# A change to a kernel

A Trainium2 kernel in Tile for eight cores. Each change is traced through the code before it is run; then its result is given, and at the end why.

## The inputs

From the reference program:

~~~python
D_MODEL = 1024
BATCH = 1
SEQ = 1024
DEPTH = 1
DEC_BATCH = 1
DEC_SEQ = 4096
PAST_LEN = 128
HEAD_DIM = 64
N_HEADS = 8
KV_HEADS = 2
GROUP = N_HEADS // KV_HEADS
D_ATTN = N_HEADS * HEAD_DIM
D_KV = KV_HEADS * HEAD_DIM
D_CONV = D_MODEL // 2
CONV_GROUPS = 8
D_MIX = D_ATTN + D_CONV
WINDOW = 128
BLOCK = 128
KEY_SPAN = BLOCK + 2 * WINDOW
CONV_K = 31
CONV_PAD = (CONV_K - 1) // 2
PROJ_WIDTH = D_ATTN + 2 * D_KV + D_ATTN + 2 * D_CONV + D_CONV
SPLITS = (D_ATTN, D_ATTN + D_KV, D_ATTN + 2 * D_KV, 2 * D_ATTN + 2 * D_KV,
          2 * D_ATTN + 2 * D_KV + 2 * D_CONV)
EPS = 1e-6
NEG = -1e30
kernel_name = "hymba_swa_conformer_encoder"
_drawn_inputs = setup_float32
def setup_float32(seed: int = 0) -> dict:
    key = jax.random.key(0)
    ks = jax.random.split(key, 12)
    f32 = jnp.float32
    x_prompt = jax.random.normal(ks[0], (BATCH, SEQ, D_MODEL), f32)
    x_sample = jax.random.normal(ks[1], (DEC_BATCH, DEC_SEQ, D_MODEL), f32)
    norm_g = 1.0 + 0.02 * jax.random.normal(ks[2], (DEPTH, D_MODEL), f32)
    w_in = jax.random.normal(ks[3], (DEPTH, D_MODEL, PROJ_WIDTH), f32) * D_MODEL ** -0.5
    attn_sink = 0.5 * jax.random.normal(ks[4], (DEPTH, N_HEADS), f32)
    dw_w = jax.random.normal(ks[5], (DEPTH, CONV_K, D_CONV), f32) * CONV_K ** -0.5
    dw_b = 0.02 * jax.random.normal(ks[6], (DEPTH, D_CONV), f32)
    conv_ln_g = 1.0 + 0.02 * jax.random.normal(ks[7], (DEPTH, D_CONV), f32)
    conv_ln_b = 0.02 * jax.random.normal(ks[8], (DEPTH, D_CONV), f32)
    w_out = jax.random.normal(ks[9], (DEPTH, D_MIX, D_MODEL), f32) * D_MIX ** -0.5
    final_g = 1.0 + 0.02 * jax.random.normal(ks[10], (D_MODEL,), f32)
    return {"x_prompt": x_prompt, "x_sample": x_sample, "norm_g": norm_g, "w_in": w_in,
            "attn_sink": attn_sink, "dw_w": dw_w, "dw_b": dw_b, "conv_ln_g": conv_ln_g,
            "conv_ln_b": conv_ln_b, "w_out": w_out, "final_g": final_g}
def setup_float32(seed=0):
    import zlib
    import numpy as np
    out = dict(_drawn_inputs(seed))
    spreads = {}
    factors = {'norm_g': 6.787,
     'attn_sink': 8.0,
     'dw_b': 18.662,
     'conv_ln_g': 34.932,
     'conv_ln_b': 35.617,
     'final_g': 8.497}
    for name, (base, spread) in spreads.items():
        noise = np.random.default_rng([zlib.crc32(name.encode()), seed]).standard_normal(out[name].shape)
        drawn = base * np.exp(spread * noise) if base else spread * noise
        out[name] = __import__('jax').numpy.asarray(drawn.astype(out[name].dtype))
    for name, factor in factors.items():
        out[name] = (out[name] * factor).astype(out[name].dtype)
    return out
def setup_inputs():
    return {k: jnp.asarray(v).astype(jnp.bfloat16) for k, v in setup_float32(0).items()}
~~~

## The kernel

This version passes the check below.

~~~python
import numpy as np
from concourse import bass, mybir
from concourse.libnrt import PhysicalAddress
from concourse.replica_groups import get_dma_mask_from_physical, logical_to_physical_core_id
BF = mybir.dt.bfloat16
F32 = mybir.dt.float32
ACT = mybir.ActivationFunctionType
ALU = mybir.AluOpType
D = 1024
NB = 5
T = NB * 128
EPS = 1e-6
SEG = (0, 544)
PADT = 704
GROUPS = [list(range(8))]
def input_shard_spec():
    ax = ("core_a", "core_b", "hbm")
    return {"x_prompt": (None, ax, None), "x_sample": (None, ax, None)}
def _tables():
    q = np.arange(128)[:, None]
    j = np.arange(384)[None, :]
    dist = np.abs(q - j + 128)
    far = np.where(dist <= 128, dist, 1e33).astype(np.float32)
    stack = (np.arange(128)[:, None] % 32 == np.arange(32)[None, :]).astype(np.float32)
    ident = np.eye(128, dtype=np.float32)
    edge = np.zeros((8, 2), np.float32)
    edge[0, 0] = 1e33
    edge[7, 1] = 1e33
    return ident, far, stack, edge
def kernel(tc, ins, outs):
    nc = tc.nc
    V, G, A, PE, SP = nc.vector, nc.gpsimd, nc.scalar, nc.tensor, nc.sync
    ident_np, far_np, stack_np, edge_np = _tables()
    ident_d = nc.inline_tensor(ident_np, "k_ident")
    far_d = nc.inline_tensor(far_np, "k_far")
    stack_d = nc.inline_tensor(stack_np, "k_stack")
    edge_d = nc.inline_tensor(edge_np, "k_edge")
    w_in = ins["w_in"][0]
    w_out_d = ins["w_out"][0]
    pid = nc.partition_id()
    from contextlib import ExitStack
    from itertools import chain, repeat
    with ExitStack() as top:
        a = top.enter_context(tc.sbuf_pool(name="a", bufs=1))
        ov = top.enter_context(tc.sbuf_pool(name="ov", bufs=1))
        wk = top.enter_context(tc.sbuf_pool(name="wk", bufs=2))
        psum = top.enter_context(tc.psum_pool(name="ps", bufs=2))
        top.enter_context(tc.manual_schedule(engines={nc.gpsimd.engine}))
        x = a.tile([128, NB, D], BF, name="x")
        mixT = a.tile([128, 8, T], BF, name="mixT")
        w_out = a.tile([128, 8, D], BF, name="w_out")
        fg = a.tile([128, D], BF, name="fg")
        ident = a.tile([128, 128], BF, name="ident")
        mhalf = a.tile([128, 8], F32, name="mhalf")
        gate = a.tile([128, 8, T], BF, name="gate")
        qT = a.tile([128, 4, T], BF, name="qT")
        kv = a.tile([128, 2, 9, 128], BF, name="kv")
        def over(shape, dt, name, offset):
            return ov.tile(shape, dt, name=name, offset=offset)
        h2 = over([128, 4, PADT], BF, "h2", 97792)
        hT = over([128, 8, T], BF, "hT", 75264)
        identf = over([128, 128], F32, "identf", 74752)
        kvr = over([128, 10, 768], BF, "kvr", 54272)
        her = over([128, 10, 256], BF, "her", 16384)
        V.memset(mixT[:, 0, 0:512], 0.0)
        dw = over([32, 512], BF, "dw", 72704)
        V.memset(dw[:], 0.0)
        A.dma_start(out=identf[:], in_=ident_d[:, :])
        ng = a.tile([128, 8], BF, name="ng")
        G.dma_start(out=ng[:], in_=ins["norm_g"][0].rearrange("(k p) -> p k", p=128))
        for tb in range(4):
            SP.dma_start(out=x[:, tb, :], in_=ins["x_sample"][0, tb * 128:(tb + 1) * 128, :])
        SP.dma_start(out=x[:, 4, :], in_=ins["x_prompt"][0])
        w = {}
        offs = {"kv": (512, 256, 16384), "u": (1280, 1024, 0), "ga": (768, 512, 37888), "q": (0, 512, 21504),
                "gc": (2304, 512, 46080)}
        for name, (c0, n, off) in offs.items():
            w[name] = over([128, 8, n], BF, "w_" + name, off)
        pieces = [("u", 512, 512, 2), ("u", 0, 512, 2), ("ga", 0, 512, 4),
                  ("gc", 0, 512, 8)]
        SP.dma_start(out=w["kv"][:], in_=w_in[:, 512:768].rearrange("(k p) n -> p k n", p=128))
        for k in (0, 4):
            SP.dma_start(out=w["q"][:, k:k + 4, :], in_=w_in[k * 128:(k + 4) * 128, 0:512].rearrange("(k p) n -> p k n", p=128))
        far = over([128, 384], F32, "far", 69632)
        SP.dma_start(out=far[:], in_=far_d[:, :])
        SP.dma_start(out=dw[0:31, :], in_=ins["dw_w"][0])
        prm = a.tile([128, 3, 4], BF, name="prm")
        for i, nm in enumerate(("dw_b", "conv_ln_g", "conv_ln_b")):
            SP.dma_start(out=prm[:, i, :], in_=ins[nm][0].rearrange("(b p) -> p b", p=128))
        sinkb = a.tile([128, 8], BF, name="sinkb")
        SP.dma_start(out=sinkb[:], in_=ins["attn_sink"][0:1, :].broadcast_to([128, 8]))
        stackf = a.tile([128, 32], F32, name="stackf")
        SP.dma_start(out=stackf[:], in_=stack_d[:, :])
        for name, h, m, kk in pieces:
            c0 = offs[name][0]
            for k in range(0, 8, kk):
                SP.dma_start(out=w[name][:, k:k + kk, h:h + m],
                             in_=w_in[k * 128:(k + kk) * 128, c0 + h:c0 + h + m].rearrange("(k p) n -> p k n", p=128))
        SP.dma_start(out=w_out[:], in_=w_out_d.rearrange("(k p) n -> p k n", p=128))
        V.memset(mhalf[:], -0.5)
        for s in (0, 9):
            V.memset(kvr[:, s, :], 0.0)
        V.memset(h2[:, :, 542:544], 0.0)
        V.memset(h2[:, :, 702:704], 0.0)
        he = a.tile([128, 4, 4, 16], BF, name="he")
        V.memset(he[:], 0.0)
        onesm = a.tile([128, 128], BF, name="onesm")
        V.memset(onesm[:], 1.0 / 512)
        ones1 = a.tile([128, 128], BF, name="ones1")
        V.memset(ones1[:], 1.0)
        V.tensor_copy(ident[:], identf[:])
        ident4 = a.tile([128, 128], BF, name="ident4")
        V.tensor_scalar(ident4[:], identf[:], 4.0, None, ALU.mult)
        ngf = a.tile([128, 8], F32, name="ngf")
        V.tensor_copy(ngf[:], ng[:])
        ss = a.tile([128, NB], F32, name="ss")
        rr = a.tile([128, NB], F32, name="rr")
        kp = psum.tile([128, 512], F32, name="kp", tag="s", bufs=3)
        vp = psum.tile([128, 512], F32, name="vp", tag="s", bufs=3)
        kvp = psum.tile([128, 2, 128], F32, name="kvp", tag="s", bufs=3)
        xn, tp = {}, {}
        def square(tb):
            junk = wk.tile([128, D], BF, name="junk", tag="t1")
            A.activation(junk[:], x[:, tb, :], ACT.Square, scale=1.0 / 32, accum_out=ss[:, tb:tb + 1])
            G.tensor_scalar(ss[:, tb:tb + 1], ss[:, tb:tb + 1], EPS, 0.0, ALU.add, ALU.add)
            G.tensor_tensor(rr[:, tb:tb + 1], ss[:, tb:tb + 1], mhalf[:, 0:1], ALU.pow)
        def normed(tb):
            xn[tb] = wk.tile([128, D], BF, name="xn", tag="t2")
            V.tensor_scalar(xn[tb][:], x[:, tb, :], rr[:, tb:tb + 1], None, ALU.mult)
            tp[tb] = psum.tile([128, 8, 128], BF, name="tp", tag="t")
            for k in range(8):
                PE.transpose(tp[tb][:, k, :], xn[tb][:, k * 128:(k + 1) * 128], ident[:])
        def moved(tb):
            tok = slice(tb * 128, (tb + 1) * 128)
            n = 8 if tb < 2 else 5
            V.tensor_tensor(hT[:, 0:n, tok], tp[tb][:, 0:n, :], ngf[:, 0:n].unsqueeze(2).broadcast_to([128, n, 128]),
                            ALU.mult)
            for k in range(n, 8):
                A.mul(hT[:, k, tok], tp[tb][:, k, :], ngf[:, k:k + 1])
        def keys(tb):
            tok = slice(tb * 128, (tb + 1) * 128)
            ko = kp[:, tok] if tb < 4 else kvp[:, 0, :]
            vo = vp[:, tok] if tb < 4 else kvp[:, 1, :]
            for k in range(8):
                PE.matmul(ko, w["kv"][:, k, 0:128], hT[:, k, tok], start=k == 0, stop=k == 7)
            for k in range(8):
                PE.matmul(vo, hT[:, k, tok], w["kv"][:, k, 128:256], start=k == 0, stop=k == 7)
        dve_order = ExitStack()
        dve_order.enter_context(tc.manual_schedule(engines={nc.vector.engine}))
        with tc.manual_schedule(engines={nc.tensor.engine}):
            for tb in range(NB):
                square(tb)
            warm = psum.tile([128, 512], F32, name="warm", tag="p", bufs=1)
            for _ in range(9):
                PE.matmul(warm[:], mixT[:, 0, 0:128], mixT[:, 0, 0:512], start=True, stop=True)
            normed(0)
            PE.matmul(warm[:], mixT[:, 0, 0:128], mixT[:, 0, 0:512], start=True, stop=True)
            normed(1)
            for _ in range(2):
                PE.matmul(warm[:], mixT[:, 0, 0:128], mixT[:, 0, 0:512], start=True, stop=True)
            for tb in range(NB):
                moved(tb)
                if tb + 2 < NB:
                    normed(tb + 2)
                keys(tb)
        wq2 = over([128, 8, 4, 2, 64], BF, "wq2", 29696)
        for g in range(2):
            V.tensor_copy(wq2[:, :, :, g, :], w["q"][:, :, g * 256:(g + 1) * 256].rearrange("p k (i n) -> p k i n", i=4))
        A.copy(kv[:, 0, 1:5, :].rearrange("p b t -> p (b t)"), kp[:])
        A.copy(kv[:, 1, 1:5, :].rearrange("p b t -> p (b t)"), vp[:])
        A.copy(kv[:, :, 7, :], kvp[:])
        kve = a.tile([128, 2, 3, 128], BF, name="kve")
        for e, s in enumerate((7, 4, 1)):
            V.tensor_copy(kve[:, :, e, :], kv[:, :, s, :])
        edge = a.tile([128, 2], F32, name="edge")
        G.dma_start(out=edge[:], in_=edge_d[bass.ds(pid, 1), :].broadcast_to([128, 2]))
        G.dma_start(out=fg[:], in_=ins["final_g"][None, :].broadcast_to([128, D]))
        bias = [over([128, 8, 384], BF, "bias0", 85504), over([128, 8, 384], BF, "bias1", 91648),
                over([128, 8, 384], BF, "bias2", 103424), over([128, 8, 384], BF, "bias3", 109568)]
        def build_bias(v):
            fv = far
            if v:
                fv = over([128, 384], F32, "farv%d" % v, 71168)
                G.tensor_copy(fv[:], far[:])
                if v & 1:
                    G.tensor_scalar(fv[:, 0:128], far[:, 0:128], edge[:, 0:1], 0.0, ALU.add, ALU.add)
                if v & 2:
                    G.tensor_scalar(fv[:, 256:384], far[:, 256:384], edge[:, 1:2], 0.0, ALU.add, ALU.add)
            for h in range(8):
                G.tensor_scalar(bias[v][:, h, :], fv[:], -(2.0 ** -(h + 1)), 0.0, ALU.mult, ALU.add)
        build_bias(0)
        with tc.collective(replica_groups=GROUPS, shared_outs=[kvr[:]], sems=1) as cc:
            inc = cc.remote_dma_broadcast_einops(kvr[:, 1:9, :], kve[:].rearrange("p a b c -> p (a b c)"),
                                                 remote_sem=cc.sems[0], repeat="R p f -> S p R f")
            cc.wait_inc(cc.sems[0], inc, acquire=[kvr[:]])
        prmf = a.tile([128, 3, 4], F32, name="prmf")
        hprm = a.tile([128, 3, 4], F32, name="hprm")
        sink = a.tile([128, 8], F32, name="sink")
        nsink = a.tile([128, 8], F32, name="nsink")
        stack = a.tile([128, 32], BF, name="stack")
        wst = a.tile([128, 16, 8], BF, name="wst")
        wc = a.tile([128, 128, 32], BF, name="wc")
        def params():
            V.tensor_copy(prmf[:], prm[:])
            V.tensor_scalar(hprm[:], prm[:], 0.5, None, ALU.mult)
            V.tensor_copy(sink[:], sinkb[:])
            V.tensor_scalar(nsink[:], sinkb[:], -1.0, None, ALU.mult)
            V.tensor_copy(stack[:], stackf[:])
            dwT = over([32, 16, 32], BF, "dwT", 73728)
            V.transpose(dwT[:].rearrange("p a b -> p (a b)"), dw[:])
            for j in range(4):
                V.tensor_scalar(wst[32 * j:32 * j + 32, :, :], dwT[:, :, j::4], 0.5, None, ALU.mult)
        def build_wc():
            G.tensor_tensor(wc[:], stack[:].unsqueeze(1).broadcast_to([128, 128, 32]),
                            wst[:].rearrange("p a k -> p (a k)").unsqueeze(2).broadcast_to([128, 128, 32]), ALU.mult)
        def banks(tags):
            while True:
                yield from tags
        def proj(wt, c0, big, small, late=False):
            for k in range(8):
                lhsT = wt[:, k, c0:c0 + 128]
                PE.matmul(big, lhsT, hT[:, k, 0:512], start=k == 0, stop=k == 7)
                if not late:
                    PE.matmul(small, lhsT, hT[:, k, 512:640], start=k == 0, stop=k == 7)
                yield
            if late:
                for k in range(8):
                    PE.matmul(small, wt[:, k, c0:c0 + 128], hT[:, k, 512:640], start=k == 0, stop=k == 7)
                yield
        BUFS = {"m": 2, "p": 1, "s": 3, "t": 2}
        def bank(tag):
            return psum.tile([128, 512], F32, name="bk_" + tag, tag=tag, bufs=BUFS[tag])
        def gates(nm, tags):
            o = 0 if nm == "ga" else 4
            for i in range(4):
                pb = bank(next(tags))
                for k in range(8):
                    PE.matmul(pb[:], w[nm][:, k, i * 128:(i + 1) * 128], hT[:, k, 0:512], start=k == 0, stop=k == 7)
                    yield
                tg = wk.tile([128, 512], BF, name="tg")
                A.activation(tg[:], pb[:], ACT.Tanh, scale=0.5)
                V.scalar_tensor_tensor(gate[:, o + i, 0:512], tg[:], 1.0, pb[:], ALU.add, ALU.mult)
            pp = bank("p")
            for i in range(4):
                for k in range(8):
                    PE.matmul(pp[:, i * 128:(i + 1) * 128], w[nm][:, k, i * 128:(i + 1) * 128], hT[:, k, 512:640],
                              start=k == 0, stop=k == 7)
                    if k % 4 == 3:
                        yield
            tg = wk.tile([128, 512], BF, name="tg")
            A.activation(tg[:], pp[:], ACT.Tanh, scale=0.5)
            V.scalar_tensor_tensor(gate[:, o:o + 4, 512:640], tg[:].rearrange("p (i t) -> p i t", i=4), 1.0,
                                   pp[:].rearrange("p (i t) -> p i t", i=4), ALU.add, ALU.mult)
        def drain(gen):
            for _ in gen:
                pass
        params()
        dve_order.close()
        def queries():
            qp = bank("p")
            for i in range(4):
                qb = bank("m")
                yield from proj(wq2[:].rearrange("p k i g n -> p k (i g n)"), i * 128, qb[:], qp[:, i * 128:(i + 1) * 128])
                A.mul(qT[:, i, 0:512], qb[:], 0.125)
            A.mul(qT[:, :, 512:640], qp[:].rearrange("p (i t) -> p i t", i=4), 0.125)
        done, ungated = set(), []
        bias_of = (bias[1], bias[0], bias[0], bias[2], bias[3])
        def attention(tb, fill):
            bt = bias_of[tb]
            fill = iter(fill) if isinstance(fill, tuple) else repeat(fill)
            s0 = tb if tb < 4 else 6
            tok = slice(tb * 128, (tb + 1) * 128)
            nm_ = wk.tile([128, 8], F32, name="nm_")
            sm = wk.tile([128, 8], F32, name="sm")
            av = wk.tile([128, 8, 64], F32, name="av", bufs=1)
            def scores(i):
                ps = []
                for g in range(2):
                    sp_ = psum.tile([128, 384], F32, name="sp_", tag="s", bufs=3)
                    PE.matmul(sp_[:], qT[64 * g:64 * g + 64, i, tok],
                              kv[64 * g:64 * g + 64, 0, s0:s0 + 3, :].rearrange("p a t -> p (a t)"),
                              start=True, stop=True)
                    ps.append(sp_)
                out = []
                for g in range(2):
                    h = 4 * g + i
                    V.tensor_tensor_reduce(ps[g][:], ps[g][:], bt[:, h, :], -1.0, nsink[:, h:h + 1],
                                           ALU.add, ALU.min, nm_[:, h:h + 1])
                    p = wk.tile([128, 384], BF, name="p", bufs=4)
                    A.activation(p[:], ps[g][:], ACT.Exp, bias=nm_[:, h:h + 1], scale=-1.0, accum_out=sm[:, h:h + 1])
                    out.append(p)
                return out
            nxt = scores(0)
            yield next(fill)
            for i in range(4):
                cur = nxt
                if i < 3:
                    nxt = scores(i + 1)
                yield next(fill)
                ptv = psum.tile([128, 512], F32, name="ptv", tag="t", bufs=2)
                pt = ptv[:].bitcast(BF)
                for g in range(2):
                    for kb in range(3):
                        c = (g * 3 + kb) * 128
                        PE.transpose(pt[:, c:c + 128], cur[g][:, kb * 128:(kb + 1) * 128], ident[:])
                pts = wk.tile([128, 2, 3, 128], BF, name="pts")
                (V.tensor_copy if i % 2 else A.copy)(pts[:].rearrange("p g k t -> p (g k t)"), pt[:, 0:768])
                yield next(fill)
                if i == 3:
                    es = wk.tile([128, 8], F32, name="es")
                    V.tensor_tensor(es[:], nm_[:], sink[:], ALU.add)
                    A.activation(es[:], es[:], ACT.Exp)
                    den = wk.tile([128, 8], F32, name="den")
                    V.tensor_tensor(den[:], es[:], sm[:], ALU.add)
                    V.tensor_scalar(den[:], den[:], 0.5, None, ALU.mult)
                    rd = wk.tile([128, 8], F32, name="rd")
                    V.reciprocal(rd[:], den[:])
                for g in range(2):
                    for kb in range(3):
                        PE.matmul(ptv[:, 384 + 64 * g:448 + 64 * g], pts[:, g, kb, :],
                                  kv[:, 1, s0 + kb, 64 * g:64 * g + 64], start=kb == 0, stop=kb == 2)
                A.copy(av[:, i::4, :], ptv[:, 384:512].rearrange("p (g d) -> p g d", g=2))
            ao = wk.tile([128, 8, 64], BF, name="ao")
            V.tensor_tensor(ao[:], av[:], rd[:].unsqueeze(2).broadcast_to([128, 8, 64]), ALU.mult)
            yield 2 * next(fill)
            aoT = psum.tile([128, 4, 128], BF, name="aoT", tag="t", bufs=2)
            for i in range(4):
                PE.transpose(aoT[:, i, :], ao[:].rearrange("p h d -> p (h d)")[:, i * 128:(i + 1) * 128], ident[:])
            if "ga" in done:
                V.tensor_tensor(mixT[:, 0:4, tok], aoT[:], gate[:, 0:4, tok], ALU.mult)
            else:
                V.tensor_copy(mixT[:, 0:4, tok], aoT[:])
                ungated.append(tok)
        hc = over([128, 4, T], BF, "hc", 97792)
        def conv_mm(pb, b, k, c):
            for q in range(4):
                PE.matmul(pb(slice(32 * q, 32 * q + 32)), wc[:, (4 * b + q) * 8 + k, :], st[:, b, q, c[0] + 4 * k:c[1] + 4 * k],
                          start=k == 0, stop=k == 7, tile_position=(0, 32 * q))
        def conv_a():
            for b in range(4):
                pb = bank("m")
                for k in range(8):
                    conv_mm(lambda r: pb[r, 0:384], b, k, (0, 384))
                    yield
                A.activation(hc[:, b, 0:384], pb[:, 0:384], ACT.Identity, bias=prmf[:, 0, b:b + 1])
        def conv_b():
            for b in range(4):
                pb = bank("m")
                for o, c in ((0, 384), (128, 544)):
                    for k in range(8):
                        conv_mm(lambda r: pb[r, o:o + 128], b, k, (c, c + 128))
                        if k % 2:
                            yield
                A.activation(hc[:, b, 384:640], pb[:, 0:256], ACT.Identity, bias=prmf[:, 0, b:b + 1])
        rbs = a.tile([128, T], BF, name="rbs")
        def conv_norm(c0, c1, waits):
            n = c1 - c0
            for _ in range(waits[0]):
                yield
            pn = bank("p")
            for b in range(4):
                PE.matmul(pn[:, 0:n], onesm[:], hc[:, b, c0:c1], start=b == 0, stop=b == 3)
            sq = over([128, 4, n], BF, "sq%d" % c0, 94208 if c0 else 37888)
            for b in range(4):
                V.tensor_tensor(hc[:, b, c0:c1], hc[:, b, c0:c1], pn[:, 0:n], ALU.subtract)
                (A.activation(sq[:, b, :], hc[:, b, c0:c1], ACT.Square) if b % 2 == 0 else
                 G.tensor_tensor(sq[:, b, :], hc[:, b, c0:c1], hc[:, b, c0:c1], ALU.mult))
            for _ in range(waits[1]):
                yield
            nb = n // 128
            for t in range(nb):
                for b in range(4):
                    PE.matmul(pn[:, n + t:n + t + 1], sq[:, b, t * 128:(t + 1) * 128], onesm[:, 0:1],
                              start=b == 0, stop=b == 3)
            ve = wk.tile([128, 8], F32, name="ve")
            V.tensor_scalar(ve[:, 0:nb], pn[:, n:n + nb], EPS, None, ALU.add)
            rs = wk.tile([128, 8], F32, name="rs")
            G.tensor_tensor(rs[:, 0:nb], ve[:, 0:nb], mhalf[:, 0:nb], ALU.pow)
            dg = wk.tile([128, 3, 128], BF, name="dg")
            for t in range(nb):
                V.tensor_scalar(dg[:, t, :], ident[:], rs[:, t:t + 1], None, ALU.mult)
            for _ in range(waits[2]):
                yield
            PE.matmul(pn[:, 0:n], ones1[:], dg[:, 0:nb, :].rearrange("p a t -> p (a t)"), start=True, stop=True)
            A.copy(rbs[:, c0:c1], pn[:, 0:n])
        def conv_out(t0, n):
            z0 = wk.tile([128, 4, n], BF, name="z0", tag="t1")
            tz = wk.tile([128, 4, n], BF, name="tz", tag="t2")
            V.tensor_tensor(z0[:], hc[:, :, t0:t0 + n], rbs[:, t0:t0 + n].unsqueeze(1).broadcast_to([128, 4, n]), ALU.mult)
            for b in range(4):
                A.activation(tz[:, b, :], z0[:, b, :], ACT.Tanh, scale=hprm[:, 1, b:b + 1], bias=hprm[:, 2, b:b + 1])
                V.tensor_scalar(z0[:, b, :], z0[:, b, :], prmf[:, 1, b:b + 1], prmf[:, 2, b:b + 1], ALU.mult, ALU.add)
            for b in (0, 2):
                (G if b else V).tensor_tensor(z0[:, b:b + 2, :], z0[:, b:b + 2, :], gate[:, 4 + b:6 + b, t0:t0 + n], ALU.mult)
                V.scalar_tensor_tensor(mixT[:, 4 + b:6 + b, t0:t0 + n], tz[:, b:b + 2, :], 1.0, z0[:, b:b + 2, :],
                                       ALU.add, ALU.mult)
        ev = {tb: (22528 + 14336 * n, "e%d" % tb) for n, tb in enumerate((1, 2, 0, 3, 4))}
        cnt = [0]
        P2P = (1, 2, 0, 4, 3)
        def along(g, h):
            for _ in g:
                next(h, None)
                yield 1
            drain(h)
        last = ExitStack()
        slots = {}
        def open_last():
            for tb in P2P:
                slots[tb] = over([128, 7, D], BF, ev[tb][1], ev[tb][0])
            slots["cc"] = last.enter_context(tc.collective(replica_groups=GROUPS,
                                                           shared_outs=[slots[tb][:] for tb in P2P], sems=16))
        def send(tb, o):
            every, cc = slots[tb], slots["cc"]
            for arm in tc.SwitchCoreId([mybir.EngineType.Pool], n=128):
                rank = arm.logical % 8
                root = arm.logical - rank
                dst = [logical_to_physical_core_id(root + r, arm.node_id_4) for r in range(8)]
                to = PhysicalAddress.from_phys(dst[0], node_id=arm.node_id_4)
                masks = [get_dma_mask_from_physical(d, dst[0]) for d in dst]
                if rank == 0:
                    cc.wait_entry_barrier(synchronizes=[every[:]])
                for sem, rows in parts(tb):
                    if rank:
                        cc.remote_dma(every[rows, rank - 1, :], o[rows, :], remote_sem=cc.sems[sem], pid=to.pnc,
                                      routing_id=to.rid, dma_engine_mask=masks[rank])
                    else:
                        cc.wait_inc(cc.sems[sem], sum(m.bit_count() for m in masks[1:]), acquire=[every[rows]])
            return every
        def parts(tb):
            at = P2P.index(tb)
            if at < 3:
                return [(4 * at + n, slice(32 * n, 32 * n + 32)) for n in range(4)]
            return [(6 + 2 * at + n, slice(64 * n, 64 * n + 64)) for n in range(2)]
        def output(tb, tg=("m", "m")):
            n_ = cnt[0]
            cnt[0] += 1
            o = over([128, D], BF, "o%d" % tb, 109568 + 2048 * n_ if n_ < 3 else 103424 + 2048 * (n_ - 3))
            s2 = wk.tile([128, 4], F32, name="s2")
            ps = [bank(t) for t in tg]
            for n in range(2):
                PE.matmul(ps[n][:], ident4[:], x[:, tb, n * 512:(n + 1) * 512], start=True, stop=False)
                yield
            for k0 in (0, 4):
                for n in range(2):
                    for k in range(k0, k0 + 4):
                        PE.matmul(ps[n][:], mixT[:, k, tb * 128:(tb + 1) * 128], w_out[:, k, n * 512:(n + 1) * 512],
                                  start=False, stop=k == 7)
                        yield
            for n in range(2):
                junk = wk.tile([128, 512], BF, name="junk2")
                A.activation(junk[:], ps[n][:], ACT.Square, scale=1.0 / 32, accum_out=s2[:, n:n + 1])
            G.tensor_scalar(s2[:, 2:3], s2[:, 0:1], s2[:, 1:2], 16 * EPS, ALU.add, ALU.add)
            G.tensor_tensor(s2[:, 3:4], s2[:, 2:3], mhalf[:, 0:1], ALU.pow)
            V.scalar_tensor_tensor(o[:, 0:512], ps[0][:], s2[:, 3:4], fg[:, 0:512], ALU.mult, ALU.mult)
            A.activation(o[:, 512:1024], ps[1][:], ACT.Copy, scale=s2[:, 3:4])
            V.tensor_tensor(o[:, 512:1024], o[:, 512:1024], fg[:, 512:1024], ALU.mult)
            every = send(tb, o)
            if tb < 4:
                dst = outs[1][0].rearrange("(r b p) f -> b p r f", r=8, b=4)[tb]
            else:
                dst = outs[0][0].rearrange("(r p) f -> p r f", r=8)
            SP.dma_start(out=dst[:, 0, :], in_=o[:], cond=pid == 0)
            for _, rows in parts(tb):
                SP.dma_start(out=dst[rows, 1:8, :], in_=every[rows], cond=pid == 0)
        def mix(main, filler):
            for n in main:
                for _ in range(n):
                    next(filler, None)
        def seq(*gens):
            for g in gens:
                for _ in g:
                    yield 1
        for s in (0, 9):
            V.memset(her[:, s, :], 0.0)
        def conv_in():
            for b in range(4):
                if b % 2 == 0:
                    pp = bank("p")
                    pv = pp[:].rearrange("p (b e t) -> p b e t", b=2, e=2)
                gb, vb = bank("m"), bank("m")
                yield from proj(w["u"], 512 + b * 128, gb[:], pv[:, b % 2, 0, :], b % 2 == 0)
                tg = wk.tile([128, 512], BF, name="tg")
                A.activation(tg[:], gb[:], ACT.Tanh, scale=0.5)
                yield from proj(w["u"], b * 128, vb[:], pv[:, b % 2, 1, :])
                V.scalar_tensor_tensor(h2[:, b, 15:527], tg[:], 1.0, vb[:], ALU.add, ALU.mult)
                if b % 2:
                    tg = wk.tile([128, 512], BF, name="tg")
                    tp_ = tg[:, 0:256].rearrange("p (b t) -> p b t", b=2)
                    A.activation(tp_, pv[:, :, 0, :], ACT.Tanh, scale=0.5)
                    V.scalar_tensor_tensor(h2[:, b - 1:b + 1, 559:687], tp_, 1.0, pv[:, :, 1, :], ALU.add, ALU.mult)
            for e, o in enumerate((559, 15, 687 - 15, 527 - 15)):
                V.tensor_copy(he[:, :, e, 0:15], h2[:, :, o:o + 15])
        top.enter_context(tc.manual_schedule(engines={nc.tensor.engine}))
        coll = ExitStack()
        cc = coll.enter_context(tc.collective(replica_groups=GROUPS, shared_outs=[her[:]], sems=1))
        build_bias(1)
        kvr6 = kvr[:].rearrange("p s (a e t) -> p s a e t", a=2, e=3)
        G.tensor_copy(kv[:, :, 0, :], kvr6[:, bass.ds(pid, 1), :, 1, :].squeeze(1))
        G.tensor_copy(kv[:, :, 6, :], kvr6[:, bass.ds(pid, 1), :, 0, :].squeeze(1))
        G.tensor_copy(kv[:, :, 5, :], kvr6[:, bass.ds(pid + 2, 1), :, 2, :].squeeze(1))
        G.tensor_copy(kv[:, :, 8, :], kvr6[:, bass.ds(pid + 2, 1), :, 0, :].squeeze(1))
        build_bias(3)
        build_bias(2)
        build_wc()
        st = over([128, 4, 4, PADT], BF, "st", 0)
        def exchange():
            inc = cc.remote_dma_broadcast_einops(her[:, 1:9, :], he[:].rearrange("p a b c -> p (a b c)"),
                                                 remote_sem=cc.sems[0], repeat="R p f -> S p R f")
            cc.wait_inc(cc.sems[0], inc, acquire=[her[:]])
            coll.close()
            her6 = her[:].rearrange("p s (b e t) -> p s b e t", b=4, e=4)
            G.tensor_copy(h2[:, :, 544:559], her6[:, bass.ds(pid, 1), :, 2, 0:15].squeeze(1))
            G.tensor_copy(h2[:, :, 0:15], her6[:, bass.ds(pid, 1), :, 3, 0:15].squeeze(1))
            G.tensor_copy(h2[:, :, 687:702], her6[:, bass.ds(pid + 2, 1), :, 0, 0:15].squeeze(1))
            G.tensor_copy(h2[:, :, 527:542], her6[:, bass.ds(pid + 2, 1), :, 1, 0:15].squeeze(1))
            for q in range(4):
                for j in range(4):
                    (SP if j % 2 else G).dma_start(out=st[32 * j:32 * j + 32, :, q, 0:PADT - 3],
                                                   in_=h2[32 * q:32 * q + 32, :, j:j + PADT - 3])
        def stream():
            yield from queries()
            yield from conv_in()
            exchange()
            yield from gates("ga", banks(("m",)))
            done.add("ga")
            for tok in ungated:
                G.tensor_tensor(mixT[:, 0:4, tok], mixT[:, 0:4, tok], gate[:, 0:4, tok], ALU.mult)
            yield from conv_a()
            yield from conv_b()
            yield from along(gates("gc", banks(("m",))), chain(conv_norm(0, 384, (2, 8, 5)), conv_norm(384, 640, (2, 8, 5))))
            conv_out(128, 256)
            open_last()
            yield from output(1)
            conv_out(0, 128)
            yield from output(2, ("p", "s"))
            conv_out(384, 256)
            yield from output(0)
        f = stream()
        for _ in range(9):
            next(f)
        mix(chain(attention(1, (8, 4, 4, 4, 4, 3, 3, 3, 3, 3)), *(attention(tb, n) for tb, n in ((2, 4), (0, 5), (4, 7), (3, 6)))), f)
        drain(f)
        drain(output(4, ("s", "s")))
        drain(output(3, ("t", "t")))
        last.close()
~~~

## The check

Each version is built for the chip and then run in the instruction-level simulator with its race detector on. The run must end, and the outputs must be finite and agree with the reference within bounds. A version can fail by a data race, a semaphore race, a deadlock, NaN or inf, wrong values, a read of memory that it has not written, or a refusal by the build. The simulator fills memory that was never written with NaN and refuses most reads of bytes that still belong to an earlier tile. Tile gives a tile its slot at its first write; tiles of one tag take their slots in the order in which the code first writes them, while other ready work may be reordered; a deadlock over slots is found when the kernel is built.

## Change 1, to the kernel above

~~~diff
--- before.py
+++ after.py
@@ -526,8 +526,8 @@
             for tok in ungated:
                 G.tensor_tensor(mixT[:, 0:4, tok], mixT[:, 0:4, tok], gate[:, 0:4, tok], ALU.mult)
             yield from conv_a()
-            yield from conv_b()
-            yield from along(gates("gc", banks(("m",))), chain(conv_norm(0, 384, (2, 8, 5)), conv_norm(384, 640, (2, 8, 5))))
+            yield from along(conv_b(), conv_norm(0, 384, (3, 9, 7)))
+            yield from along(gates("gc", banks(("m",))), conv_norm(384, 640, (3, 9, 7)))
             conv_out(128, 256)
             open_last()
             yield from output(1)
~~~

### Trace

1. Hunk, in `stream()`. First line: `yield from conv_b()` becomes `along(conv_b(), conv_norm(0, 384, (3, 9, 7)))`. This touches `hc`, `sq0` at 37888, PSUM tag "p", tags `ve`/`rs`/`dg`, and `rbs[:, 0:384]`. Second line: `gates("gc")` keeps only `conv_norm(384, 640, (3, 9, 7))`, touching `sq384` at 94208 and the same tags. No semaphore line changes.

2. Yield counts. `conv_b` has 4 b × 2 ranges × 4 odd k = 32 yields. `gates("gc")` has 4×8 + 4×2 = 40. `along` yields once per main yield, so the total stays 72. Pulls: queries 32, conv_in 17+16+17+16 = 66 (98), ga 40 (138), conv_a 170, conv_b 202, gc 242. The later code meets attention at the same pulls as before; `ungated` and `done` are unaffected.

3. Does `conv_norm(0)` read `hc` before it is written? `conv_a`'s last `A.activation(hc[:, b, 0:384], ...)` is traced when the generator resumes after its last yield, before `along` starts. The helper's first `next` comes after `conv_b`'s first yield; three waits later the mean matmul reads columns 0:384. All four b are written by then, and Tile orders the ACT write against the PE read.

4. Does `conv_b` collide with it in `hc`? `conv_b` writes `hc[:, b, 384:640]`; `conv_norm(0)` reads and writes `hc[:, b, 0:384]`. For b=0 that is elements 384..639 against 0..383, and for b=3 the same ranges plus 1920. The ranges are disjoint.

5. Does the second norm see all of its columns? `along` ends with `drain(h)` after `conv_b` is exhausted, so the fourth activation into 384:640 is traced before `conv_norm(384)` starts.

6. Tag "p", one buffer. `conv_norm` yields 3+9+7 = 19 times and finishes on its 20th `next`. In the first `along`, 32 calls are available, so pn0 is finished with its `A.copy(rbs...)` before the gc gates. In the second, pn384 finishes at call 20; `pp = bank("p")` comes only on the 33rd advance of gates, after 32 yields. The order is pn0, pn384, pp, with no tile opened while an earlier one still has untraced accesses. The earlier user, ga's `pp`, had its last reads traced before `conv_a`. No slot cycle.

7. PSUM groups. `conv_b` accumulates in "m" banks while pn's matmuls run between its k steps. The Trainium skill's PSUM page confines a `first_mm` clear to the output's own 2 KiB bank, so pn's `start` cannot clear `conv_b`'s partial sums. Within pn, 384 mean columns plus 3 variance columns make 387 ≤ 512. The mean is read by the subtracts before sq feeds the variance matmuls, and `ve` is read before `dg` feeds the last matmul. Each variance column closes its group before the next starts. Row tiles do not arise: `tile_position=(0, 32 * q)` varies columns only.

8. `sq0` bytes: 4×384×2 = 3072, 37888..40960. This lies in `w_ga` (37888..46080), whose last matmul is traced by pull 138. `st` ends at 22528, so `conv_b`'s moving reads miss it; `wc` is in pool `a`. `wq2` ends at 29696+8192 = 37888 exactly. Gc weights start at 46080. Closed.

9. `sq384`: 2048 bytes, 94208..96256, within `bias1` (91648..97792). `bias1` serves attention(0), which ends at pull 9+42+44+55 = 150, before 202. Slot e4 ends at 79872+14336 = 94208. Closed. e2 (36864..51200) covers `sq0`, but `open_last()` follows both norms.

10. Could engine order deadlock? PE and Pool follow written order. The variance matmul waits on ACT and Pool squares; those wait on DVE subtracts and the mean matmul, all traced earlier. Pool's preceding work includes the exchange copies, DMAs and `ungated` multiplies; none awaits a later PE instruction. `ve`, `rs` and `dg` have two buffers for two sequential uses. Attention uses "s" and "t", so no new contention arises in "m".

11. Consumers: `conv_out(128, 256)` reads `hc` and `rbs` for 128:384, and it is traced after both norms. The operands are unchanged in form and engine, so the arithmetic is the same.

12. The riskiest new access is the in-place normalisation of `hc[:, b, 0:384]` during `conv_b`; it closes at `hc[:, b, 384:640]`, a disjoint range. The next is the single "p" bank, closed by 20 calls against 33. No fault is found; the forecast is a pass.

Verdict before the run: it passes the check (chance of passing: 93 in 100).

### Result

The version passed the check.

## Why change 1 passed

A near version deadlocked:

~~~text
concourse.bass_interp.DeadlockException: Deadlock detected!
Tile bk_p_1846 (needed by I-1847, InstMatmult from kernel.py::246) is waiting for a slot of tag 'p' of pool 'ps' (bufs=1); all of that tag's slots are held by bk_p_1770.
Tile e2_1909 (needed by I-1913, InstRemoteDMABroadcastHostgenTriggerAnt from kernel.py::410) is waiting for a slot of tag 'offset=36864 bytes=14336 bufs=1 align_bytes=32' of pool 'ov' (bufs=1); live tiles on the bytes of that tag's free slots: w_gc_144.
[cut]
~~~

From that version to this one:

~~~diff
--- before.py
+++ after.py
@@ -527,6 +527,6 @@
                 G.tensor_tensor(mixT[:, 0:4, tok], mixT[:, 0:4, tok], gate[:, 0:4, tok], ALU.mult)
             yield from conv_a()
-            yield from conv_b()
-            yield from along(gates("gc", banks(("m",))), chain(conv_norm(0, 384, (2, 9, 7)), conv_norm(384, 640, (2, 10, 8))))
+            yield from along(conv_b(), conv_norm(0, 384, (3, 9, 7)))
+            yield from along(gates("gc", banks(("m",))), conv_norm(384, 640, (3, 9, 7)))
             conv_out(128, 256)
             open_last()
~~~

The place most easily broken is tag "p", where `BUFS` gives one buffer, together with the PE queue, which `tc.manual_schedule(engines={nc.tensor.engine})` keeps in written order. The rule comes from the code and the message: if the first write of a new "p" tile stands in the PE order before the last PE write of the tile that holds the slot, neither can go.

In `gates`, `pp = bank("p")` comes on advance 33, after 32 yields. `along` advances the norm once after each gate advance. In the near version the chained waits (2, 9, 7) and (2, 10, 8) give 18 + 20 = 38 yields, so the second norm ends on call 39. The gate tail's first matmul on `pp` therefore precedes `PE.matmul(pn[:, 0:n], ones1[:], ...)`, whose `A.copy` must release `pn`. The waiter bk_p_1846 and the holder bk_p_1770 are likely `pp` and that `pn`. The wait of e2_1909 on w_gc_144 follows from the same stall, since the gate matmuls still read `w["gc"]`.

In this version `along(conv_b(), conv_norm(0, 384, (3, 9, 7)))` moves the first norm under `conv_b`, which takes no "p" tile. Only `conv_norm(384, 640, (3, 9, 7))` runs under the gates: 19 yields, finished on call 20, before advance 33. The kernel before the change was safe too, with 15 + 15 = 30 yields and an end on call 31.

On a chip. No chip run of this version is shown, and a pass in the simulator leaves that open.

The trace in hindsight. The forecast was right. Step 6 decided it: 19 yields, the 20th `next`, and `pp` on the 33rd advance all recount correctly. The yield totals (138, 170, 202, 242), attention(0) at pull 150 and the byte ranges of `sq0`, `sq384`, e2 and e4 also recount. Step 12 put the disjoint `hc` columns first and the "p" bank second; the near run shows the bank is where it breaks. The pass settles the step 10 doubt about a build-time cycle. Step 10 covered Pool's earlier work with a general statement, not instruction by instruction.

To carry over. When generators are interleaved on an engine kept in written order and share a one-buffer PSUM tag, count each helper's yields against the advance at which the main generator first writes its own tile of that tag. If the helper's tile holds the slot, the helper's last PE write must come first.
